# Decoder layers: gated linear recurrence, two SwiGLU blocks, and rotary attention

A Trainium2 kernel in Tile, and a series of changes to it. Each change is traced through the code, then its result is given.

The kernel keeps eight `h` tiles of 512 tokens resident and runs a gated linear recurrence, a SwiGLU block, attention with rotary tables and a second SwiGLU block over them. Weight products use three matmuls on high and low halves; `Stream` loads raw weight pieces into the two `wr` slots, splits them on Activation and another engine into `wh` and `wl`, and hands them out through `get`. `swiglu` works through the five entries of `ORDERS`, combining weight blocks fetched into `raws`, turning each entry's result with `results` and `land` and projecting it in `out_block`, the last one in the loop over `p.last`. Semaphores and slots follow from recorded reads and writes, and inside `manual_schedule` the named engines keep the order of the code. The generator `rotary` is advanced between steps of the first SwiGLU block to build its tables.

## The inputs

The reference program's inputs, by name, type and shape:

~~~text
x: float32 [1, 512, 1024]
positions: int32 [1, 512]
a_norm: float32 [1, 1024]
a_w_in: float32 [1, 1024, 2048]
a_conv_w: float32 [1, 4, 1024]
a_conv_b: float32 [1, 1024]
a_gate_a_w: float32 [1, 8, 128, 128]
a_gate_a_b: float32 [1, 1024]
a_gate_x_w: float32 [1, 8, 128, 128]
a_gate_x_b: float32 [1, 1024]
a_lambda: float32 [1, 1024]
a_w_out: float32 [1, 1024, 1024]
a_ffn_norm: float32 [1, 1024]
a_ffn_w_in: float32 [1, 1024, 5632]
a_ffn_w_out: float32 [1, 2816, 1024]
kv_norm: float32 [1024]
w_kv: float32 [1024, 1536]
k_norm: float32 [3, 128]
b_norm: float32 [1, 1024]
b_w_q: float32 [1, 1024, 3072]
b_q_norm: float32 [1, 3, 128]
b_w_o: float32 [1, 1024, 1024]
b_ffn_norm: float32 [1, 1024]
b_ffn_w_in: float32 [1, 1024, 5632]
b_ffn_w_out: float32 [1, 2816, 1024]
~~~

## The kernel

This version passes the check below. Parts that the changes do not touch are left out, as marked.

~~~python
import itertools
import math
import numpy as np
import concourse.bass as bass
from concourse import mybir
F32 = mybir.dt.float32
F32R = mybir.dt.float32r
BF16 = mybir.dt.bfloat16
I32 = mybir.dt.int32
AF = mybir.ActivationFunctionType
ALU = mybir.AluOpType
PSUM = bass.MemoryType.PSUM
D = 1024
T = 512
KB = 8
HID = 2816
HB = HID // 128
EPS = 1e-6
NEG = 1e30
MAGIC = 12582912.0
INV_FREQ = [1.0, 0.44036659598350525, 0.1939227432012558, 0.08539710193872452,
            0.03760603070259094, 0.016560440883040428, 0.007292664609849453,
# ... lines 23 to 25 left out
MIDDLE = "S1.T1 GA.B11 GB.B21 L S2.T2 O O S3.T3 O S4.B22 O UB.T4"
ORDERS = ["GA.B11 GB.B21 O S1.T1 S2.T2 O S3.T3 S4.B22 UB.T4", MIDDLE, MIDDLE, MIDDLE,
          "S1.T1 GA.B11 GB.B21 L S2.T2 O S3.T3 S4.B22 UB.T4 O O L O"]
C_AN, C_AF, C_KV, C_BN, C_BF, C_CB, C_GA, C_GX, C_LAM, C_CW = [8 * i for i in range(10)]
N_PAR = C_CW + 32
def _three(v):
    a = round(v * 512.0) / 512.0
    b = round((v - a) * 2097152.0) / 2097152.0
    return a, b, v - a - b
def behind(tc, inst, f):
    tc.add_manual_dep(inst.ins, f.ins.name, mybir.DependencyInfo(
        mybir.DependencyClass.NoSync, mybir.DependencyReason.DATA), reason="order")
class Pool:
    def __init__(self, pool):
        self.pool = pool
    def tile(self, shape, dtype, **k):
        n = shape[-1]
        step = 64 // (2 if dtype == BF16 else 4)
        if math.prod(shape[1:]) % step:
            n = -(-n // step) * step
        return self.pool.tile([*shape[:-1], n], dtype, **k)[..., :shape[-1]]
class Stream:
    def __init__(self, tc, nc, pool, pieces, ahead_load, ahead_split):
        self.tc, self.nc, self.pool, self.pieces = tc, nc, pool, pieces
        self.al, self.asp = ahead_load, ahead_split
        self.raw, self.parts = {}, {}
        self.nl = self.ns = self.cut = 0
        self.hold, self.gate = {}, {}
    def _load(self, i):
        ap = self.pieces[i][0]
        if ap is None:
            return []
        r = self.pool.tile([128, 1024], F32, name=f"wr{i}", tag="wr", bufs=2)
        if len(ap.shape) == 3:
            self.raw[i] = (r, ap.shape[1] * ap.shape[2])
            def load():
                a = self.nc.sync.dma_start(r.rearrange("q (b c) -> q b c", b=ap.shape[1]), ap)
                if i in self.gate:
                    behind(self.tc, a, self.gate[i])
            return [load]
        w = ap.shape[-1]
        self.raw[i] = (r, w)
        return [lambda c=c, q=q: q.dma_start(r[:, c], ap[:, c]) for c, q in
                itertools.zip_longest(self._cuts(i, w), self.queues if i < self.cut else (), fillvalue=self.nc.sync)]
    def _cuts(self, i, w):
        return [slice(0, 256), slice(256, 512), slice(512, 1024)] if i < self.cut else [slice(0, w)]
    def _split(self, i):
        nc = self.nc
        hi = self.pool.tile([128, 1024], F32R, name=f"wh{i}", tag="wh")
        lo = self.pool.tile([128, 1024], F32R, name=f"wl{i}", tag="wl")
        self.parts[i] = (hi, lo)
        if self.pieces[i][0] is None:
            return [lambda: self.pieces[i][1](hi, lo, *self.pieces[i][2:])]
        r, w = self.raw.pop(i)
        def do(c):
            with self.tc.high_priority():
                nc.scalar.copy(hi[:, c], r[:, c])
                kind = self.pieces[i][1]
                if kind == "dma":
                    nc.scalar.mul(lo[:, c], r[:, c], -1.0)
                    nc.gpsimd.dma_start(lo[:, c], self.pieces[i][0][:, c], accum_op=ALU.add)
                else:
                    eng = nc.gpsimd if kind == "pool" else nc.vector
                    a = eng.tensor_tensor(lo[:, c], r[:, c], hi[:, c].bitcast(F32), ALU.subtract)
                    if i in self.hold:
                        behind(self.tc, a, self.hold[i])
        return [lambda c=c: do(c) for c in self._cuts(i, w)]
    def start(self, n, *queues):
        self.cut = self.nl = self.ns = n
        self.queues = queues
        loads, splits = zip(*[(self._load(i), self._split(i)) for i in range(n)])
        return [[x[j] for x in y] for y in (loads, splits) for j in range(3)]
    def load_to(self, i):
        while self.nl < min(len(self.pieces), i + 1):
            for step in self._load(self.nl):
                step()
            self.nl += 1
    def prefetch(self, i):
        n = len(self.pieces)
        self.load_to(i + self.al)
        while self.ns < min(n, i + self.asp + 1):
            for step in self._split(self.ns):
                step()
            self.ns += 1
    def get(self, i):
        self.prefetch(i)
        return self.parts.pop(i)
def trunk(tc, A, out):
    nc = tc.nc
    V, S, G, PE = nc.vector, nc.scalar, nc.gpsimd, nc.tensor
    def mm3(ps, w, x, first, last, on=False):
        (wh, wl), (xh, xl) = w, x
        PE.matmul(ps, wh, xh, start=first, stop=False, skip_group_check=on)
        PE.matmul(ps, wh, xl, start=False, stop=False, skip_group_check=on)
        PE.matmul(ps, wl, xh, start=False, stop=last, skip_group_check=on)
    pieces = []
    def add_pieces(aps, kind="", but=0):
        start = len(pieces)
        pieces.extend((a, "" if but and i % but == 0 else kind) for i, a in enumerate(aps))
        return start
# ... lines 126 to 130 left out
    class Ffn:
        def __init__(self, wi, wo, gain):
# ... lines 133 to 138 left out
            for q, names in enumerate(ORDERS):
                waiting = list(range(0, 8, 2 if q else 4))
                for name in names.split():
                    if name == "O":
                        m = waiting.pop(0)
                        if q:
                            w = self.wo[m:m + 2, :, 512 * q - 256:512 * q + 256]
                        else:
                            w = self.wo[m:m + 4, :, :256]
                        self.steps.append(("out", q, m, add_pieces([w.rearrange("b q c -> q b c")])))
                    elif name == "L":
                        self.steps.append(("parts",))
                    else:
                        first = len(pieces)
                        for kk in range(2):
                            pieces.append((None, lambda hi, lo, *a: self.split(*a, hi, lo), q, name, kk))
                        self.steps.append(("product", q, name, first))
            self.last = [add_pieces([self.wo[m][:, 128 * (HB - 4):128 * HB]]) for m in range(8)]
        def part(self, u, q, k, i):
            b = (HB if u else 0) + 2 + 4 * q + 2 * i
            return self.wi[b:b + 2, :, 512 * k:512 * k + 512].rearrange("b q c -> q b c")
    p_f1 = Ffn("f1_in", "f1_out", C_AF)
    p_kv = add_pieces([A["w_kv"][i] for i in range(12)])
    p_q = add_pieces([A["w_q"][i] for i in (*range(24), *range(20, 24))], "dma")
    p_o = add_pieces([A["w_o"][i] for i in range(8)], "dma")
    p_f2 = Ffn("f2_in", "f2_out", C_BF)
    with tc.tile_pool(name="keep", bufs=1) as kp, tc.tile_pool(name="wts", bufs=3) as wp, \
            tc.tile_pool(name="ps", bufs=1, space=PSUM) as pp:
        kp, wp = Pool(kp), Pool(wp)
        ws = Stream(tc, nc, wp, pieces, 2, 1)
        rotation = itertools.cycle(["mm", "mm", "mm", "X"])
        def bank(tag=None, name="ps"):
            tag = tag or next(rotation)
            return pp.tile([128, 512], F32, name=name, tag=tag, bufs={"mm": 3, "PT": 2}.get(tag, 1))
        h = [kp.tile([128, T], F32, name=f"h{k}") for k in range(KB)]
        xhs, xls = (kp.tile([128, KB * T], F32R, name=n).rearrange("q (k t) -> q k t", k=KB) for n in ("xh", "xl"))
        xh, xl = ([x[:, k] for k in range(KB)] for x in (xhs, xls))
        par = kp.tile([128, 128], F32, name="par")[:, :N_PAR]
        ident = kp.tile([128, 128], F32, name="ident")
        ones = kp.tile([128, 128], F32, name="ones")
        ones_r = kp.tile([128, 128], F32R, name="ones_r")
        ssum = kp.tile([128, T], F32, name="ssum")
        def run(steps):
            for step in steps:
                step()
# ... lines 184 to 194 left out
        def rsqrt(v, pool, tag):
            w = v.shape[-1]
            y = pool.tile([128, w], F32, name=tag + "y", tag=tag + "y")
            a = pool.tile([128, w], F32, name=tag + "a", tag=tag + "a")
# ... lines 199 to 207 left out
            return y
        def split(src, gain, hi, lo):
            a = S.activation(hi, src, AF.Copy, scale=gain)
            V.scalar_tensor_tensor(lo, src, gain, hi.bitcast(F32), ALU.mult, ALU.subtract)
            return a
        def halve(src, hi, lo, eng=None):
            S.copy(hi, src)
            (eng or V).tensor_tensor(lo, src, hi.bitcast(F32), ALU.subtract)
        def squares(k, pool, tag="sq", bufs=1):
            if k == 0:
                S.activation(ssum, h[0], AF.Square)
            else:
                sq = pool.tile([128, T], F32, name="sq", tag=tag, bufs=bufs)
                S.activation(sq, h[k], AF.Square)
                return V.tensor_add(ssum, ssum, sq)
        def gain(c, k):
            return par[:, c + k:c + k + 1]
        def mean_squares(pool, views, tag):
            ps = bank("O")
            for j, v in enumerate(views):
                PE.matmul(ps[:, j:j + 1], v, ones[:, 0:1], start=True, stop=True)
            v = pool.tile([128, len(views)], F32, name=tag + "v", tag=tag + "v")
            V.tensor_scalar(v, ps[:, :len(views)], 1.0 / D, EPS, ALU.mult, ALU.add)
            return v, rsqrt(v, pool, tag)
        def norm_factors(pool):
            return mean_squares(pool, [ssum[:, 128 * n:128 * n + 128] for n in range(4)], "nr")[1]
        def diagonals(dh, dl, r):
            for n in range(4):
                c = slice(128 * n, 128 * n + 128)
                V.tensor_scalar(dh[:, c], ident, r[:, n:n + 1], None, ALU.mult)
                a = V.scalar_tensor_tensor(dl[:, c], ident, r[:, n:n + 1], dh[:, c].bitcast(F32),
                                           ALU.mult, ALU.subtract)
            return a
        def spread(dh, dl, rb, copy):
            ps = bank("O")
            PE.matmul(ps, ones_r, dh, start=True, stop=False)
            PE.matmul(ps, ones_r, dl, start=False, stop=True)
            copy(rb, ps)
            return rb
        def norm_rows(pool, r, hold):
            dh, dl = (pool.tile([128, T], F32R, name=n, tag="q", bufs=3) for n in ("dgh", "dgl"))
            ws.hold[hold] = diagonals(dh, dl, r)
            return spread(dh, dl, pool.tile([128, T], F32, name="rb", bufs=1), V.tensor_copy)
# ... lines 251 to 262 left out
        with tc.tile_pool(name="lru", bufs=2) as lp, \
                tc.tile_pool(name="few", bufs=2) as ls:
            lp = Pool(lp)
            small = Pool(ls)
            warm = lp.tile([128, T], F32, name="warm", tag="y", bufs=4).bitcast(BF16)[:, :T]
# ... lines 268 to 271 left out
            with tc.high_priority():
                lam = par[:, C_LAM:C_LAM + 8]
                sp4, nsp8 = (small.tile([128, 8], F32, name=n, bufs=1) for n in ("sp4", "nsp8"))
                l1 = small.tile([128, 8], F32, name="l1", bufs=1)
                l2 = small.tile([128, 8], F32, name="l2", bufs=1)
                l3 = small.tile([128, 8], F32, name="l3", bufs=1)
# ... lines 278 to 300 left out
            def in_block(i, tag=None, between=None, at=5):
                ps = bank(tag)
                wh, wl = ws.get(i)
                for k in range(KB):
                    c = slice(128 * k, 128 * k + 128)
                    mm3(ps, (wh[:, c], wl[:, c]), (xh[k], xl[k]), k == 0, k == KB - 1)
                    if k == at and between:
                        between()
                return ps
# ... lines 310 to 319 left out
            def soon(fn, *args):
                with tc.high_priority():
                    norm.append(fn(*args))
# ... lines 323 to 326 left out
            gwh, gwl = ([lp.tile([128, 1024], F32R, name=f"{n}{i}", bufs=1) for i in range(2)] for n in ("gwh", "gwl"))
            for g in range(2):
                raw = lp.tile([128, 1024], F32, name="gwr", tag="rate", bufs=4)
                nc.sync.dma_start(raw, A["gates"][g])
                S.copy(gwh[g], raw)
                behind(tc, V.tensor_tensor(gwl[g], raw, gwh[g].bitcast(F32), ALU.subtract), ws.hold[4])
            def perm(t):
                return t.rearrange("q (n i p) -> q n p i", n=4, i=32, p=4)
            def mine(t):
                return t.rearrange("q (n p i) -> q n p i", n=4, p=4, i=32)
            hgh = [lp.tile([128, T], F32R, name=f"hgh{k}", bufs=1) for k in range(KB)]
            hgl = [None] * KB
            gated = [lp.tile([128, T], F32, name=f"gated{k}", bufs=1) for k in range(KB)]
            rate, tau, runs, done = [None] * 4, [None] * 4, [], []
            def act_order(inst):
                for f in runs:
                    behind(tc, inst, f)
            def end_run():
                runs[:], done[:] = done, []
            def x_block(b, ps):
                xp = lp.tile([128, 640], F32, name="xp", bufs=2)[:, :T + 4]
                G.memset(xp[:, 0:3], 0.0)
                out_of_bank = V.tensor_tensor(perm(xp[:, 3:3 + T]), mine(ps), mine(rb), ALU.mult)
                xc = lp.tile([128, T], F32, name="xc", bufs=5)
                cw = [par[:, C_CW + 4 * b + j:C_CW + 4 * b + j + 1] for j in range(4)]
                if b < 4:
                    S.activation(xc, xp[:, 0:T], AF.Identity, bias=gain(C_CB, b), scale=cw[0])
                else:
                    G.tensor_scalar(xc, xp[:, 0:T], cw[0], gain(C_CB, b), ALU.mult, ALU.add)
                def taps(first=None):
                    for j in range(1, 4):
                        a = V.scalar_tensor_tensor(xc, xp[:, j:j + T], cw[j], xc, ALU.mult, ALU.add)
                        if first and j == 1:
                            behind(tc, a, first)
                if b == 4:
                    put_off.pop()(out_of_bank)
                if b == 3:
                    put_off.append(taps)
                else:
                    taps()
                return b, xc
            def x_parts(b, xc):
                parts = [lp.tile([128, T], F32R, name=n) for n in ("xch", "xcl")]
                with tc.high_priority():
                    halve(xc, *parts)
                return b, xc, parts
            def x_gates(b, xc, parts):
                c = slice(128 * b, 128 * b + 128)
# ... lines 375 to 378 left out
                if b % 2 == 0:
                    rate[b // 2] = lp.tile([128, 2 * T], F32, name="rate", bufs=4)
                    tau[b // 2] = lp.tile([128, 2 * T], F32, name="tau", bufs=4)
                r = rate[b // 2][:, sl]
                act_order(S.activation(r, pr, AF.Sigmoid, bias=gain(C_GA, b)))
                ig = lp.tile([128, T], F32, name="ig")
# ... lines 385 to 387 left out
            def decays(half):
# ... lines 389 to 394 left out
                for t in tau[2 * half:2 * half + 2]:
                    done.append(S.activation(t, t, AF.Sqrt))
                    act_order(done[-1])
                end_run()
            def recur(b):
                a, t = (x[b // 2][:, T * (b % 2):T * (b % 2) + T] for x in (rate, tau))
                V.scalar_tensor_tensor(gated[b], a, 1.0, gated[b], ALU.add, ALU.mult)
                V.tensor_tensor(gated[b], gated[b], t, ALU.mult)
                V.tensor_tensor_scan(gated[b], a, gated[b], 0.0, ALU.mult, ALU.add)
            def y_block(b, ps):
                y = lp.tile([128, T], F32, name="y", bufs=4)
                V.tensor_tensor(y, ps, rb, ALU.mult)
                return b, y
            def y_gate(b, y):
                z = lp.tile([128, T], F32, name="z", tag="xc", bufs=5)
                act_order(S.activation(perm(z), mine(y), AF.Gelu_apprx_tanh))
                V.tensor_tensor(z, z, gated[b], ALU.mult)
                hgl[b] = lp.tile([128, T], F32R, name="hgl", tag=f"gated{b}", bufs=1)
                halve(z, hgh[b], hgl[b])
            xs, ys, decayed, ready, put_off = [], [], [], 0, []
            ws.asp = 2
            for i, m in enumerate(lru_order):
                ps = first.pop(0) if first else in_block(p_in + i)
                if i in (5, 6, 8, 9):
                    for _ in range(2):
                        b = xs[0][0]
                        x_gates(*xs.pop(0))
                    if b % 4 == 3:
                        decays(b // 4)
                        decayed += range(b - 3, b + 1)
                        ready += 1
                if m < 8:
                    ys.append(y_block(m, ps))
                else:
                    xs.append(x_block(m - 8, ps))
                if i in (3, 5, 6, 8):
                    xs[:2] = [x_parts(*x) for x in xs[:2]]
                if i not in (6, 9):
                    for b in decayed[:2]:
                        recur(decayed.pop(0))
# ... lines 435 to 437 left out
            def end_a(m, ps):
                V.tensor_tensor(mine(h[m]), mine(h[m]), perm(ps), ALU.add)
                split(h[m], gain(C_AF, m), xh[m], xl[m])
                squares(m, lp, "q", 3)
            for ms in ((0, 1), *((m,) for m in range(2, 8))):
                parts = [ws.get(p_aout + m) for m in ms]
                first = [bank() for m in ms]
                for k in range(KB):
                    c = slice(128 * k, 128 * k + 128)
                    for ps, (wh, wl) in zip(first, parts):
                        mm3(ps, (wh[:, c], wl[:, c]), (hgh[k], hgl[k]), k == 0, k == KB - 1)
                for m, ps in zip(ms, first):
                    end_a(m, ps)
        def by_time(t):
            return t.rearrange("q (t a i) -> q a t i", t=4, a=4)
        def in_turn(t):
            return t.rearrange("q (a t i) -> q a t i", t=4, a=4)
        class Temps:
            def __init__(self, pool):
                self.pool = pool
            def tile(self, shape, dtype, name, **k):
                t = self.pool.tile([128, 2 * T], dtype, name=name, tag="e", bufs=N_TMP)
                return t[:, :shape[1]] if len(shape) == 2 else t.rearrange("q (i t) -> q i t", i=2)
        def swiglu(fp, p, after, meanwhile=iter(())):
            ws.asp, ws.al = 2, 9
            temps = Temps(fp)
            def chunk():
                return [fp.tile([128, 4, T], F32R, name=n, bufs=1) for n in ("gh", "gl")]
            homes = {n: [x[:, 4 * k:4 * k + 4, 256 * t:256 * t + 256] for x in (xhs, xls)]
                     for n, k, t in (("B11", 0, 0), ("B21", 1, 0), ("B22", 1, 1), ("T4", 0, 1))}
            sums = [fp.tile([128, 4, T], F32R, name=f"T{i}", bufs=1) for i in range(1, 4)]
            for i, x in enumerate(sums):
                homes[f"T{i + 1}"] = [x[:, 2 * w:2 * w + 2].rearrange("q a (b t) -> q (a b) t", b=2) for w in range(2)]
            chunks = {}
            def pair_tile(name="e"):
                return temps.tile([128, 2, T], F32, name=name)
            def turn_tile():
                return fp.tile([128, 16, 4, 32], F32, name="wt", bufs=1)
            def quarters(x):
                return x.rearrange("q a (b t) -> q (a b) t", b=2)
            d = turn_tile().rearrange("q a b i -> q (a b i)").rearrange("q (w k t) -> q w k t", w=2, k=4)
            d0, d1 = (d[:, i] for i in range(2))
            x22, t = (quarters(pair_tile(n)) for n in ("x22", "t"))
            late = slice(256, 512)
            def differences(k, dst):
                for i in range(4):
                    x = h[4 * k + i]
                    V.tensor_tensor(dst[:, i], x[:, 0:256], x[:, late], ALU.subtract)
            def gained(dst, src, k):
                for i in range(4):
                    S.activation(dst[:, i], src(i), AF.Copy, scale=gain(p.gain, 4 * k + i))
            def combine(dst, src, x, op):
                for i in range(4):
                    V.scalar_tensor_tensor(dst[:, i], src(i), gain(p.gain, i), x[:, i], ALU.mult, op)
            def make_t1():
                differences(0, d0)
                for i in range(4):
                    split(d0[:, i], gain(p.gain, i), *(x[:, i] for x in homes["T1"]))
            def make_t23():
                gained(x22, lambda i: h[4 + i][:, late], 1)
                combine(t, lambda i: d0[:, i], x22, ALU.add)
                combine(x22, lambda i: h[i][:, late], x22, ALU.subtract)
            def parts_t23():
                for n, src in (("T2", t), ("T3", x22)):
                    S.activation(homes[n][0], src, AF.Copy, scale=-1.0)
                for n, src in (("T2", t), ("T3", x22)):
                    hi, lo = homes[n]
                    V.scalar_tensor_tensor(lo, src, -1.0, hi.bitcast(F32), ALU.mult, ALU.subtract)
            def make_t4():
                differences(1, d1)
                gained(d1, lambda i: d1[:, i], 1)
                combine(d0, lambda i: d0[:, i], d1, ALU.subtract)
            raws = {}
            def fetch(q, n):
                if q == len(ORDERS):
                    return
                r = raws[q, n] = fp.tile([128, 4, 512], F32, name=n, bufs=1)
                u, k = {"GA": (0, 0), "GB": (0, 1), "S1": (1, 0), "S3": (0, 0), "UB": (1, 1)}[n]
                for i in range(2):
                    c = r[:, 2 * i:2 * i + 2]
                    nc.sync.dma_start(c, p.part(u, q, k, i))
                    if n in ("S1", "S3"):
                        nc.gpsimd.dma_start(c, p.part(1, q, n == "S1", i), accum_op=ALU.add)
            def split_weights(q, name, kk, hi, lo):
                n = name[:2]
                home = {"S2": "S1", "S4": "GB"}.get(n, n)
                def half(n):
                    return raws[q, n][:, :, 256 * kk:256 * kk + 256]
                def add(n, other):
                    V.tensor_tensor(half(n), half(n), half(other), ALU.add)
# ... lines 528 to 541 left out
            def plain_block(j, b, i):
                ps = bank("mm" if plain else "X")
                wh, wl = ws.get(i)
                for k in range(KB):
                    c = slice(128 * k, 128 * k + 128)
                    mm3(ps, (wh[:, c], wl[:, c]), (xh[k], xl[k]), k == 0, k == KB - 1)
                plain[b] = ps
                if b == 0:
                    make_t1()
                    p.r = norm_factors(fp)
                    rows.extend(temps.tile([128, T], F32R, name=n) for n in ("dgh", "dgl"))
                    diagonals(*rows, p.r)
                elif b == HB:
                    rows[:] = [spread(*rows, fp.tile([128, 768], F32, name="rb", bufs=1)[:, :T], S.copy)]
            def plain_pair(j):
                if j == 0:
                    plain["g"], plain["w"] = pair_tile("g"), pair_tile("w")
                g, w = (plain[n][:, j] for n in "gw")
                V.tensor_tensor(g, plain[j], rows[0], ALU.mult)
                S.activation(g, g, AF.Silu)
                V.scalar_tensor_tensor(w, plain[HB + j], -1.0, rows[0], ALU.mult, ALU.mult)
                V.tensor_tensor(w, w, g, ALU.mult)
            def plain_parts():
                chunks[0] = chunk()
                halve(plain["w"], *(x[:, 2:4] for x in chunks[0]))
            def gate(half, ps, part):
                for i in range(2):
                    V.tensor_tensor(part[:, i], ps[i], part[:, i], ALU.add)
                    S.activation(part[:, i], part[:, i], AF.Silu, scale=p.r[:, 2 * half + i:2 * half + i + 1])
            turned = {}
            def results(q, half, up, part):
                if q not in turned:
                    turned[q] = turn_tile()
                for i in range(2):
                    j = 2 * half + i
                    V.scalar_tensor_tensor(part[:, i], up[i], p.r[:, j:j + 1], part[:, i], ALU.mult, ALU.mult)
                for i in range(2):
                    j = 2 * half + i
                    V.transpose(turned[q][:, :, j], part[:, i].rearrange("q (b i) -> q b i", i=32))
            def land(q):
                if q + 1 < len(ORDERS):
                    hi, lo = chunks[q + 1] = chunk()
                else:
                    hi, lo = chunks[q + 1] = sums[:2]
                src = turned.pop(q).rearrange("q (m b) t i -> q m b (t i)", b=4)
                for a in range(4):
                    for b in range(4):
                        (nc.gpsimd if a == 0 else nc.sync).dma_start(
                            lo[32 * b:32 * b + 32, :, 128 * a:128 * a + 128].bitcast(F32), src[32 * a:32 * a + 32, :, b])
            def parts_of():
                hi, lo = chunks[max(chunks)]
                for m in range(4):
                    S.copy(hi[:, m], lo[:, m].bitcast(F32))
                    V.tensor_tensor(lo[:, m], lo[:, m].bitcast(F32), hi[:, m].bitcast(F32), ALU.subtract)
            def product(q, name, first):
                n, x = name.split(".")
                begins = n in ("GA", "GB", "S1")
# ... lines 599 to 619 left out
                elif n == "S4":
                    gate(1, ps, acc["after S2", q])
                    results(q, 1, [acc["after S3", q][:, i] for i in range(2)], acc["after S2", q])
                elif n == "UB":
                    results(q, 0, ps, acc["after GA", q])
                    land(q)
            def out_block(c, m, i):
                nb = 2 if c else 4
                wh, wl = (t.rearrange("q (b k m) -> q b k m", b=nb, m=128) for t in ws.get(i))
                nk = 8 // nb
                src = [x if c else x[:, 2:4] for x in chunks[c]]
                for b in range(nb):
                    ps = bank("X" if b == 2 else "mm")
                    for k in range(nk):
                        mm3(ps, (wh[:, b, k], wl[:, b, k]), [x[:, k] for x in src], k == 0, k == nk - 1)
                    x = h[m + b]
                    if c:
                        V.tensor_tensor(by_time(x), by_time(x), in_turn(ps), ALU.subtract)
                    else:
                        V.tensor_tensor(x, x, ps, ALU.subtract)
            early = {1: make_t23, 2: lambda: (parts_t23(), plain_pair(0)), 3: lambda: plain_pair(1), 4: plain_parts,
                     8: lambda: (make_t4(), halve(d0, *homes["T4"]))}
            E = mybir.EngineType
            with tc.manual_schedule(engines={E.PE, E.DVE, E.Activation, E.SP, E.Pool}):
                ws.load_to(p.steps[2][3])
                fetch(0, "GA")
                ws.load_to(p.steps[3][3])
                for n in ("GB", "S1"):
                    fetch(0, n)
                for s, (kind, *what) in enumerate(p.steps):
                    if kind == "product" and what[0] == len(ORDERS) - 1:
                        ws.al = 4
                    {"plain": plain_block, "product": product, "out": out_block, "parts": parts_of}[kind](*what)
                    early.get(s, lambda: None)()
                    if s == 0:
                        fetch(0, "S3")
                        fetch(0, "UB")
                    if s == 9 or s > 12 and (kind == "out" or kind == "product" and what[1][:2] in ("S3", "S4")):
                        next(meanwhile, None)
                for _ in meanwhile:
                    pass
            with tc.manual_schedule(engines={mybir.EngineType.PE}):
                for ms in ((0, 1), *((m,) for m in range(2, 8))):
                    parts = [ws.get(p.last[m]) for m in ms]
                    banks = [bank("mm") for m in ms]
                    for ps, (wh, wl) in zip(banks, parts):
                        for k in range(4):
                            c = slice(128 * k, 128 * k + 128)
                            mm3(ps, (wh[:, c], wl[:, c]), [x[:, k] for x in chunks[len(ORDERS)]], k == 0, k == 3)
                    for m, ps in zip(ms, banks):
                        after(m, ps)
            ws.asp, ws.al = 1, 2
        with tc.tile_pool(name="tables", bufs=1) as rp:
            rp = Pool(rp)
            with tc.tile_pool(name="ffn1", bufs=2) as fp:
                fp = Pool(fp)
                tables = []
                def make_tables():
                    tables.extend((yield from rotary(nc, A, rp, fp)))
                def after_f1(m, ps):
                    V.tensor_tensor(by_time(h[m]), by_time(h[m]), in_turn(ps), ALU.subtract)
                    split(h[m], gain(C_KV, m), xh[m], xl[m])
                    squares(m, Temps(fp))
                swiglu(fp, p_f1, after_f1, make_tables())
            with tc.tile_pool(name="att", bufs=2) as ap:
                ap = Pool(ap)
                attention(tc, A, ap, ws, dict(locals()))
        with tc.tile_pool(name="ffn2", bufs=2) as fp:
            fp = Pool(fp)
            def after_f2(m, ps):
                halves = [(slice(0, 2), nc.scalar), (slice(2, 4), nc.sync)]
                for c, queue in halves if m == 7 else [(slice(0, 4), nc.sync)]:
                    x = by_time(h[m])[:, :, c]
                    V.tensor_tensor(x, x, in_turn(ps)[:, :, c], ALU.subtract)
                    c = slice(128 * c.start, 128 * c.stop)
                    queue.dma_start(out[m][:, c], h[m][:, c])
            swiglu(fp, p_f2, after_f2)
N_TMP = 6
N_KN = 4
STATS = 5
N_PR = 4
LAG = 3
START_Q = 10
def rotary(nc, A, rp, tp):
    V, S = nc.vector, nc.scalar
    rp.tile([128, 16], F32, name="pad")
    far = rp.tile([128, 4, 160], BF16, name="far", bufs=1)
    nc.sync.dma_start(far, A["far"])
    grow = rp.tile([128, 6, 128], F32, name="grow", bufs=1)
    nc.sync.dma_start(grow, A["row_gains"])
    pos = rp.tile([128, 8], I32, name="pos", bufs=1)
    nc.sync.dma_start(pos, A["pos"])
    inv = rp.tile([128, 16], F32, name="inv", bufs=1)
    nc.sync.dma_start(inv, A["inv_freq"])
    posf = rp.tile([128, 8], F32, name="posf", bufs=1)
    cc = rp.tile([128, 8, 16], F32, name="cc", bufs=1)
    ss = rp.tile([128, 8, 2, 16], F32, name="ss", bufs=1)
    tmp = tp.tile([128, 768], F32, name="rtmp", tag="rb", bufs=1)
    ang, a1, a0, s1, k2, t = (tmp[:, 128 * i:128 * i + 128] for i in range(6))
    yield
    yield
    yield
    V.tensor_scalar(grow[:, 3:6], grow[:, 3:6], -(128.0 ** -0.5), None, ALU.mult)
    V.tensor_copy(posf, pos)
    V.tensor_tensor(ang.rearrange("q (c f) -> q c f", f=16), posf.unsqueeze(2).to_broadcast([128, 8, 16]),
                    inv.unsqueeze(1).to_broadcast([128, 8, 16]), ALU.mult)
    two_pi = 2.0 * math.pi
    def rounded(dst, src, f):
        V.tensor_scalar(dst, src, f, MAGIC, ALU.mult, ALU.add)
        V.tensor_scalar(dst, dst, -MAGIC, None, ALU.add)
    def fma(dst, x, c, y):
        V.scalar_tensor_tensor(dst, x, c, y, ALU.mult, ALU.add)
# ... lines 732 to 774 left out
def attention(tc, A, ap, ws, env):
    nc = tc.nc
    V, S, G, PE = nc.vector, nc.scalar, nc.gpsimd, nc.tensor
# ... lines 778 to 781 left out
    ap.tile([128, 112], F32, name="pad", bufs=1)
    def by_phase(t):
        return t.rearrange("q (n p i) -> q p n i", n=4, p=4)
    def phases(t):
        return t.rearrange("q (p n i) -> q p n i", n=4, p=4)
    sph = ap.tile([128, T], F32, name="sph", tag="kn", bufs=N_KN)
    G.tensor_copy(phases(sph), by_phase(ssum))
    views = [t[:, 128 * j:128 * j + 128] for t in (ssum, sph) for j in range(4)]
    epsv = ap.tile([128, 8], F32, name="epsv", bufs=1)
    rstd = []
    def stats():
        msq, r = env["mean_squares"](ap, views, "ms")
        rstd.append(r)
        V.tensor_scalar(epsv, msq, EPS, None, ALU.mult)
        S.dma_start(near, A["near"])
    near = ssum.bitcast(BF16).rearrange("q (p k) -> q p k", p=4)
    def collect(raw, nh, j, n, st, tab, g_row):
        if j == 0:
            st["sq"] = ap.tile([128, n * nh], F32, name="sqc", tag=f"sqc{nh}").rearrange("q (t i) -> q t i", i=nh)
            st["kn"] = []
        dst = ap.tile([128, 512], F32, name="kn", tag="kn", bufs=N_KN)
# ... lines 803 to 810 left out
    def rotate(x, nh, tab):
        a = ap.tile([128, 4, 32], F32, name="ra", tag="ra")[:, :nh]
        b = ap.tile([128, 4, 32], F32, name="rbt", tag="rbt", bufs=1)[:, :nh]
        cct = cc[:, tab].unsqueeze(1).unsqueeze(1).to_broadcast([128, nh, 2, 16])
        sst = [ss[:, tab, c, :].unsqueeze(1).to_broadcast([128, nh, 16]) for c in range(2)]
        V.tensor_tensor(*(v.rearrange("q h (c f) -> q h c f", c=2) for v in (a, x[:, :, 0:32])), cct, ALU.mult)
        V.tensor_tensor(b[:, :, 0:16], x[:, :, 16:32], sst[0], ALU.mult)
        V.tensor_tensor(b[:, :, 16:32], x[:, :, 0:16], sst[1], ALU.mult)
        V.tensor_tensor(x[:, :, 0:32], a, b, ALU.add)
    def normed(st, nh, tab, turn, lag, tiles=range(4)):
        kn = dict(zip(tiles, st["kn"]))
        first, n = tiles[0], len(tiles)
        def factors():
            sq = st["sq"]
            V.scalar_tensor_tensor(sq, sq, 1.0 / 128.0,
                                   epsv[:, tab + first:tab + first + n].unsqueeze(2).to_broadcast([128, n, nh]),
                                   ALU.mult, ALU.add)
            st["r"] = rsqrt(sq.rearrange("q t i -> q (t i)"), ap, f"qr{nh}")
        def scale(t):
            j = nh * (t - first)
            x = kn[t].rearrange("q (h d) -> q h d", d=128)[:, :nh]
            V.tensor_tensor(x, x, st["r"][:, j:j + nh].unsqueeze(2).to_broadcast([128, nh, 128]), ALU.mult)
# ... lines 833 to 836 left out
    later, now = [], [0]
    def at(steps, fn):
        later.append((now[0] + steps, len(later), fn))
        later.sort(key=lambda e: e[:2])
    def tick():
        now[0] += 1
        while later and later[0][0] <= now[0]:
            later.pop(0)[2]()
# ... lines 845 to 863 left out
    kh, kl = ([[ap.tile([128, 512], F32R, name=f"{n}{g}{a}", bufs=1) for g in range(3)] for a in range(2)]
              for n in ("kh", "kl"))
    vh, vl = ([ap.tile([128, 3, 512], F32R, name=f"{n}{a}", bufs=1) for a in range(2)] for n in ("vh", "vl"))
    v2h, v2l = (ap.tile([128, 2, 512], F32R, name=n, tag=n, bufs=1) for n in ("ph", "pl"))
    xph, xpl = [], []
    for k in range(KB):
        tags = (("qt", 12), ("qt", 12)) if k < 6 else (("qh", 3), ("ql", 3))
        for lst, src, (tag, bufs), eng in ((xph, xh, tags[0], S.copy), (xpl, xl, tags[1], G.tensor_copy)):
            lst.append(ap.tile([128, T], F32R, name="xp", tag=tag, bufs=bufs))
# ... lines 873 to 893 left out
                def shift(i=t // 2):
                    cs = slice(256 * i, 256 * i + 256)
                    for src, dst in ((v2h, vh), (v2l, vl)):
                        for b, r, w in ((1, lo_half, hi_half), (2, hi_half, lo_half)):
                            for a in range(2):
                                nc.gpsimd.dma_start(dst[a][w, b, cs].bitcast(F32).rearrange("q (p d) -> q p d", p=2),
                                              src[r, i].bitcast(F32).rearrange("q (p a d) -> q a p d", p=2, a=2)[:, a])
                at(2, shift)
            if t == 3:
                def turn(j, rows):
                    c = slice(128 * j, 128 * j + 128)
                    pt = bank("PT")
                    for i in range(2):
                        PE.transpose(pt[:, 128 * i:128 * i + 128], rows[:, 128 * i:128 * i + 128], ident)
                    for a in range(2):
                        halve(pt[:, 128 * a:128 * a + 128], kh[a][g][:, c], kl[a][g][:, c])
# ... lines 910 to 915 left out
    def project_q(kv):
        early, late, every = range(2), range(2, 4), range(4)
        passes = [(0, every), (1, every), (2, early), (2, late)] if kv else [(g, every) for g in range(3)]
        for j, (g, tiles) in enumerate(passes):
            def done_q(t, ps, g=g, st={}, tiles=tiles, j=j):
                collect(ps, 4, t - tiles[0], len(tiles), st, t, 3 + g)
                if t == tiles[-1]:
                    def turn(j, rows):
                        pt = bank("X" if kv and g else "PT")
                        for i in range(4):
                            PE.transpose(pt[:, 128 * i:128 * i + 128], rows[:, 128 * i:128 * i + 128], ident)
                        q = ap.tile([128, 4, 4, 32], F32, name="qt", bufs=12)
                        S.copy(q, pt.rearrange("q (h p i) -> q p h i", h=4, p=4))
                        qt[j, kv, g] = q
                        if not kv and not j:
                            query_part(0, 0, g)
                    normed(st, 4, 0, turn, {3: 7}.get(j, 8), tiles)
            yield from project(p_q + 12 * kv + 4 * j, xh, xl, done_q, tiles)
    def first(fn):
        def run(*args):
            with tc.high_priority():
                return fn(*args)
        return run
    o_t = ap.tile([128, 4, 384], F32, name="o_t", bufs=1)
    qs_, prs, phs, pos_, filling = {}, {}, {}, {}, [True]
    def query_part(kv, n, g):
        if kv and n % 2:
            tags = (f"kh{g}0", f"kl{g}0", 1)
        else:
            tags = ("qh", "ql", 3)
        qh, ql = [ap.tile([128, 512], F32R, name=x, tag=x, bufs=tags[2]) for x in tags[:2]]
        halve(qt.pop((n, kv, g)).rearrange("q p h i -> q (p h i)"), qh, ql)
        qs_[kv, n, g] = qh, ql
    def query_parts(kv, n):
        for g in range(3):
            if (kv, n, g) not in qs_:
                query_part(kv, n, g)
    def scores(kv, n, p):
# ... lines 954 to 971 left out
        pr = ap.tile([128, 512], F32, name="pr", tag="pr", bufs=N_PR)
        mn = ap.tile([128, 2], F32, name="mn", bufs=4)
# ... lines 974 to 978 left out
    def softmax(n, p, ps, pr, mn, g0, w, nb):
# ... lines 980 to 987 left out
        den = ap.tile([128, 1], F32, name="den", bufs=4)
# ... lines 989 to 991 left out
    def blocks(n, p):
        nb = 1 if n == 0 else 2
        return [(0, n - nb + 1 + j) for j in range(nb)] + [(g, p) for g in ((1,) if n < 2 else (1, 2))]
    def turned(kv, n, p):
# ... lines 996 to 1001 left out
        if p % 2 == 0:
            tags = ("vh0", "vl0") if kv and p else ("ph", "pl")
            phs[kv, n, p // 2] = [ap.tile([128, 4, 2, 128], F32R, name=x, tag=x, bufs=1) for x in tags]
# ... lines 1005 to 1032 left out
    def attend():
        units = [(kv, n, p) for kv in range(2) for n in range(4) for p in range(4)]
        for u in range(32 + LAG):
            if u >= LAG:
                turned(*units[u - LAG])
            yield u + 0.4
            if u < 32:
                scores(*units[u])
            yield u + 1.0
            if u >= LAG and (u - LAG) % 2:
                values(*units[u - LAG])
# ... lines 1044 to 1057 left out
    def drain(*its):
        for it in its:
            for _ in it:
                pass
    def move():
        for i in range(4):
            halve(o_t[:, i, :], xh[i][:, 0:384], xl[i][:, 0:384])
# ... lines 1065 to 1091 left out
    def blocks(w):
        k, n = w.shape
        return w.reshape(k // 128, 128, n // 128, 128).transpose(2, 1, 0, 3).reshape(n // 128, 128, k)
    def cols(v):
        return v.reshape(8, 128).T
# ... lines 1097 to 1121 left out
def _masks():
# ... lines 1123 to 1125 left out
    n, j = np.repeat(np.arange(4), 32)[None], np.tile(np.arange(32), 4)[None]
# ... lines 1127 to 1132 left out
    return [np.tile(np.where(ok, 0.0, NEG).astype(ml_dtypes.bfloat16), (4, 1, 1)) for ok in (near, far)]
def kernel(**inputs):
# ... lines 1135 to 1139 left out
    args = {k: nc.dram_tensor(f"in_{k}", v.shape, mybir.dt.from_np(v.dtype), kind="ExternalInput").ap()
            for k, v in arrays.items()}
    out = nc.dram_tensor("out_h", (8, 128, 512), F32, kind="ExternalOutput").ap()
# ... lines 1143 to 1148 left out
~~~

## The check

Each version is built for the chip and then run in the instruction-level simulator with its race detector on. The run must end, and the outputs must be finite and agree with the reference within bounds. A version can fail by a data race (a PSUM bank conflict among them), a semaphore race, a deadlock, NaN or inf, wrong values, a read of memory that it has not written, or a refusal by the build. The simulator fills memory that was never written with NaN and refuses most reads of bytes that still belong to an earlier tile. Tile gives a tile its slot at its first write; tiles of one tag take their slots in the order in which the code first writes them, while other ready work may be reordered; a deadlock over slots is found when the kernel is built.

## Change 1, to the kernel above

~~~diff
--- before.py
+++ after.py
@@ -353,17 +353,8 @@
                     S.activation(xc, xp[:, 0:T], AF.Identity, bias=gain(C_CB, b), scale=cw[0])
                 else:
                     G.tensor_scalar(xc, xp[:, 0:T], cw[0], gain(C_CB, b), ALU.mult, ALU.add)
-                def taps(first=None):
-                    for j in range(1, 4):
-                        a = V.scalar_tensor_tensor(xc, xp[:, j:j + T], cw[j], xc, ALU.mult, ALU.add)
-                        if first and j == 1:
-                            behind(tc, a, first)
-                if b == 4:
-                    put_off.pop()(out_of_bank)
-                if b == 3:
-                    put_off.append(taps)
-                else:
-                    taps()
+                for j in range(1, 4):
+                    V.scalar_tensor_tensor(xc, xp[:, j:j + T], cw[j], xc, ALU.mult, ALU.add)
                 return b, xc
             def x_parts(b, xc):
                 parts = [lp.tile([128, T], F32R, name=n) for n in ("xch", "xcl")]
~~~

The change applies the three convolution taps of every block inside `x_block` right away, dropping the deferral of block 3's taps through `put_off` and the edge from `out_of_bank`. Two things are to be checked: whether every `xc` has all its taps before `x_parts` splits it, and whether each `xp` slot is rewritten only after the taps of the block that held it have read it.

`x_block` runs `for j in range(1, 4):` before `return b, xc`, for every block. The first writer of `xc` is `S.activation` for `b < 4` and `G.tensor_scalar` otherwise; each tap then reads and rewrites `xc` on the vector engine. `xs` receives the pair only from that return, and `x_parts` takes its entries from `xs` in a later statement. Both reads in `halve(xc, *parts)` are thus recorded after the third tap and wait for it; `tc.high_priority()` ranks ready work and removes no dependency. Every split sees all three taps.

Tag `xp` has `bufs=2`, and a tile's first write is `G.memset(xp[:, 0:3], 0.0)`. The memset two blocks later gets the slot when every access of the earlier tile is done, its taps included. Those taps need only their own `xp` and `xc` and columns of `par`, so the wait ends. Columns 0 to 2 come from the memset and 3 to 514 from the bank, and the third tap ends at column 514, so no unwritten column is read.

Verdict: it passes the check.

Result: the version passed the check.

## Change 2, on top of change 1

~~~diff
--- before.py
+++ after.py
@@ -346,7 +346,7 @@
             def x_block(b, ps):
                 xp = lp.tile([128, 640], F32, name="xp", bufs=2)[:, :T + 4]
                 G.memset(xp[:, 0:3], 0.0)
-                out_of_bank = V.tensor_tensor(perm(xp[:, 3:3 + T]), mine(ps), mine(rb), ALU.mult)
+                V.tensor_tensor(perm(xp[:, 3:3 + T]), mine(ps), mine(rb), ALU.mult)
                 xc = lp.tile([128, T], F32, name="xc", bufs=5)
                 cw = [par[:, C_CW + 4 * b + j:C_CW + 4 * b + j + 1] for j in range(4)]
                 if b < 4:
@@ -402,7 +402,7 @@
                 V.tensor_tensor(z, z, gated[b], ALU.mult)
                 hgl[b] = lp.tile([128, T], F32R, name="hgl", tag=f"gated{b}", bufs=1)
                 halve(z, hgh[b], hgl[b])
-            xs, ys, decayed, ready, put_off = [], [], [], 0, []
+            xs, ys, decayed, ready = [], [], [], 0
             ws.asp = 2
             for i, m in enumerate(lru_order):
                 ps = first.pop(0) if first else in_block(p_in + i)
@@ -487,10 +487,10 @@
             def make_t23():
                 gained(x22, lambda i: h[4 + i][:, late], 1)
                 combine(t, lambda i: d0[:, i], x22, ALU.add)
+                S.activation(homes["T2"][0], t, AF.Copy, scale=-1.0)
                 combine(x22, lambda i: h[i][:, late], x22, ALU.subtract)
-            def parts_t23():
-                for n, src in (("T2", t), ("T3", x22)):
-                    S.activation(homes[n][0], src, AF.Copy, scale=-1.0)
+                S.activation(homes["T3"][0], x22, AF.Copy, scale=-1.0)
+            def low_t23():
                 for n, src in (("T2", t), ("T3", x22)):
                     hi, lo = homes[n]
                     V.scalar_tensor_tensor(lo, src, -1.0, hi.bitcast(F32), ALU.mult, ALU.subtract)
@@ -552,9 +552,9 @@
                 S.activation(g, g, AF.Silu)
                 V.scalar_tensor_tensor(w, plain[HB + j], -1.0, rows[0], ALU.mult, ALU.mult)
                 V.tensor_tensor(w, w, g, ALU.mult)
-            def plain_parts():
-                chunks[0] = chunk()
-                halve(plain["w"], *(x[:, 2:4] for x in chunks[0]))
+                if j:
+                    chunks[0] = chunk()
+                    halve(plain["w"], *(x[:, 2:4] for x in chunks[0]))
             def gate(half, ps, part):
                 for i in range(2):
                     V.tensor_tensor(part[:, i], ps[i], part[:, i], ALU.add)
@@ -628,24 +628,19 @@
                         V.tensor_tensor(by_time(x), by_time(x), in_turn(ps), ALU.subtract)
                     else:
                         V.tensor_tensor(x, x, ps, ALU.subtract)
-            early = {1: make_t23, 2: lambda: (parts_t23(), plain_pair(0)), 3: lambda: plain_pair(1), 4: plain_parts,
+            early = {1: make_t23, 2: lambda: (low_t23(), plain_pair(0)), 3: lambda: plain_pair(1),
                      8: lambda: (make_t4(), halve(d0, *homes["T4"]))}
             E = mybir.EngineType
             with tc.manual_schedule(engines={E.PE, E.DVE, E.Activation, E.SP, E.Pool}):
                 ws.load_to(p.steps[2][3])
                 fetch(0, "GA")
                 ws.load_to(p.steps[3][3])
-                for n in ("GB", "S1"):
+                for n in ("GB", "S1", "S3", "UB"):
                     fetch(0, n)
                 for s, (kind, *what) in enumerate(p.steps):
-                    if kind == "product" and what[0] == len(ORDERS) - 1:
-                        ws.al = 4
                     {"plain": plain_block, "product": product, "out": out_block, "parts": parts_of}[kind](*what)
                     early.get(s, lambda: None)()
-                    if s == 0:
-                        fetch(0, "S3")
-                        fetch(0, "UB")
-                    if s == 9 or s > 12 and (kind == "out" or kind == "product" and what[1][:2] in ("S3", "S4")):
+                    if s > 12:
                         next(meanwhile, None)
                 for _ in meanwhile:
                     pass
@@ -695,13 +690,13 @@
     V, S = nc.vector, nc.scalar
     rp.tile([128, 16], F32, name="pad")
     far = rp.tile([128, 4, 160], BF16, name="far", bufs=1)
-    nc.sync.dma_start(far, A["far"])
+    S.dma_start(far, A["far"])
     grow = rp.tile([128, 6, 128], F32, name="grow", bufs=1)
-    nc.sync.dma_start(grow, A["row_gains"])
+    S.dma_start(grow, A["row_gains"])
     pos = rp.tile([128, 8], I32, name="pos", bufs=1)
-    nc.sync.dma_start(pos, A["pos"])
+    S.dma_start(pos, A["pos"])
     inv = rp.tile([128, 16], F32, name="inv", bufs=1)
-    nc.sync.dma_start(inv, A["inv_freq"])
+    S.dma_start(inv, A["inv_freq"])
     posf = rp.tile([128, 8], F32, name="posf", bufs=1)
     cc = rp.tile([128, 8, 16], F32, name="cc", bufs=1)
     ss = rp.tile([128, 8, 2, 16], F32, name="ss", bufs=1)
~~~

The change removes `put_off`, computes the `T2`, `T3` and chunk 0 parts earlier, fetches `S3` and `UB` before the steps, keeps `ws.al` at 9, advances `meanwhile` oftener and loads `rotary`'s inputs from `S`. Two things are to be checked: whether every `wr` load queued on SP before `land` can get its slot without `land`'s data, and whether `homes["T2"]` and `homes["T3"]` read finished sources.

`prefetch(i)` loads through piece i+9, then splits through i+2, and `manual_schedule` fixes the order of SP, Activation and DVE. In the last entry of `ORDERS`, let `UB.T4` own pieces u and u+1. The two `O` before `L` are u+2 and u+3, the `O` after it is u+4, and `p.last` starts at u+5. Taking u-1, the second `S4` piece, queues the load of u+8 ahead of `land(q)`.

Tag `wr` has 2 slots, so u+8 needs u+6 split. That split comes when `out_block` gets u+4, behind `parts_of`, whose `S.copy` reads what `land` writes. `land`'s sync DMAs stand behind the load, and SP itself performs a DMA's semaphore wait (the Trainium skill, "DMA: Bandwidth & Descriptors"). Load waits for split, split for `parts_of`, `parts_of` for `land`, `land` for load.

At the other place, `combine` finishes `t`, and later `x22`, before the `S.activation` that reads each. That holds, but the circle leaves no schedule.

Verdict: it deadlocks.

Result: the version deadlocked.

~~~text
DeadlockException: Deadlock detected!
Tile wr119_3618 (needed by I-3619, InstDMACopy from kernel.py::68) is waiting for a slot of tag 'wr' of pool 'wts' (bufs=2); all of that tag's slots are held by wr117_3580, wr118_3600.
If the tiles on a line above must be live at the same time, raise bufs= for their tag or give some of them another tag.
  line 1129, in kernel: with _tile.TileContext(nc) as tc:
~~~

## Change 3, on top of change 1

~~~diff
--- before.py
+++ after.py
@@ -346,7 +346,7 @@
             def x_block(b, ps):
                 xp = lp.tile([128, 640], F32, name="xp", bufs=2)[:, :T + 4]
                 G.memset(xp[:, 0:3], 0.0)
-                out_of_bank = V.tensor_tensor(perm(xp[:, 3:3 + T]), mine(ps), mine(rb), ALU.mult)
+                V.tensor_tensor(perm(xp[:, 3:3 + T]), mine(ps), mine(rb), ALU.mult)
                 xc = lp.tile([128, T], F32, name="xc", bufs=5)
                 cw = [par[:, C_CW + 4 * b + j:C_CW + 4 * b + j + 1] for j in range(4)]
                 if b < 4:
@@ -402,7 +402,7 @@
                 V.tensor_tensor(z, z, gated[b], ALU.mult)
                 hgl[b] = lp.tile([128, T], F32R, name="hgl", tag=f"gated{b}", bufs=1)
                 halve(z, hgh[b], hgl[b])
-            xs, ys, decayed, ready, put_off = [], [], [], 0, []
+            xs, ys, decayed, ready = [], [], [], 0
             ws.asp = 2
             for i, m in enumerate(lru_order):
                 ps = first.pop(0) if first else in_block(p_in + i)
@@ -450,7 +450,7 @@
                 t = self.pool.tile([128, 2 * T], dtype, name=name, tag="e", bufs=N_TMP)
                 return t[:, :shape[1]] if len(shape) == 2 else t.rearrange("q (i t) -> q i t", i=2)
         def swiglu(fp, p, after, meanwhile=iter(())):
-            ws.asp, ws.al = 2, 9
+            ws.asp, ws.al = 2, 4
             temps = Temps(fp)
             def chunk():
                 return [fp.tile([128, 4, T], F32R, name=n, bufs=1) for n in ("gh", "gl")]
@@ -487,10 +487,10 @@
             def make_t23():
                 gained(x22, lambda i: h[4 + i][:, late], 1)
                 combine(t, lambda i: d0[:, i], x22, ALU.add)
+                S.activation(homes["T2"][0], t, AF.Copy, scale=-1.0)
                 combine(x22, lambda i: h[i][:, late], x22, ALU.subtract)
-            def parts_t23():
-                for n, src in (("T2", t), ("T3", x22)):
-                    S.activation(homes[n][0], src, AF.Copy, scale=-1.0)
+                S.activation(homes["T3"][0], x22, AF.Copy, scale=-1.0)
+            def low_t23():
                 for n, src in (("T2", t), ("T3", x22)):
                     hi, lo = homes[n]
                     V.scalar_tensor_tensor(lo, src, -1.0, hi.bitcast(F32), ALU.mult, ALU.subtract)
@@ -552,9 +552,9 @@
                 S.activation(g, g, AF.Silu)
                 V.scalar_tensor_tensor(w, plain[HB + j], -1.0, rows[0], ALU.mult, ALU.mult)
                 V.tensor_tensor(w, w, g, ALU.mult)
-            def plain_parts():
-                chunks[0] = chunk()
-                halve(plain["w"], *(x[:, 2:4] for x in chunks[0]))
+                if j:
+                    chunks[0] = chunk()
+                    halve(plain["w"], *(x[:, 2:4] for x in chunks[0]))
             def gate(half, ps, part):
                 for i in range(2):
                     V.tensor_tensor(part[:, i], ps[i], part[:, i], ALU.add)
@@ -628,24 +628,19 @@
                         V.tensor_tensor(by_time(x), by_time(x), in_turn(ps), ALU.subtract)
                     else:
                         V.tensor_tensor(x, x, ps, ALU.subtract)
-            early = {1: make_t23, 2: lambda: (parts_t23(), plain_pair(0)), 3: lambda: plain_pair(1), 4: plain_parts,
+            early = {1: make_t23, 2: lambda: (low_t23(), plain_pair(0)), 3: lambda: plain_pair(1),
                      8: lambda: (make_t4(), halve(d0, *homes["T4"]))}
             E = mybir.EngineType
             with tc.manual_schedule(engines={E.PE, E.DVE, E.Activation, E.SP, E.Pool}):
-                ws.load_to(p.steps[2][3])
+                ws.load_to(2)
                 fetch(0, "GA")
-                ws.load_to(p.steps[3][3])
-                for n in ("GB", "S1"):
+                ws.load_to(3)
+                for n in ("GB", "S1", "S3", "UB"):
                     fetch(0, n)
                 for s, (kind, *what) in enumerate(p.steps):
-                    if kind == "product" and what[0] == len(ORDERS) - 1:
-                        ws.al = 4
                     {"plain": plain_block, "product": product, "out": out_block, "parts": parts_of}[kind](*what)
                     early.get(s, lambda: None)()
-                    if s == 0:
-                        fetch(0, "S3")
-                        fetch(0, "UB")
-                    if s == 9 or s > 12 and (kind == "out" or kind == "product" and what[1][:2] in ("S3", "S4")):
+                    if s > 12:
                         next(meanwhile, None)
                 for _ in meanwhile:
                     pass
~~~

The change sets `ws.al` to 4, makes the opening loads `load_to(2)` and `load_to(3)`, fetches `S3` and `UB` before the steps, moves the `T2`, `T3` and chunk 0 parts earlier, and advances `meanwhile` after every step past 12. Two things are to be checked: whether SP's new order of fetches and `wr` loads contains no circular wait, and whether `chunks[0]` is split from a complete `plain["w"]`.

`load_to` compares `self.nl` with an absolute piece index, and the recurrence has already taken more than four pieces, so `load_to(2)` and `load_to(3)` issue nothing. SP begins with five `fetch` calls of two sync DMAs each, filling the first tiles of five names in the new pool; none needs a `wr` slot. The `wr` loads then come from `prefetch(i)`, through i+4, followed by splits through i+2. With 2 slots, load i+4 needs no split beyond i+2, issued in that same call. In the last order, `UB.T4`'s second piece u+1 brings loads through u+5 and the split of u+3 before `land(q)`, so nothing ahead of `land` needs its data.

`plain_pair(0)` writes `w[:, 0]` after step 2, and `plain_pair(1)` writes `w[:, 1]` after step 3. Only the latter enters `if j:`, after its last `V.tensor_tensor(w, w, g, ALU.mult)`, so `halve` waits for both halves. It writes `x[:, 2:4]`, exactly what `out_block` reads when `c` is 0.

Verdict: it passes the check.

Result: the version passed the check.
